# A change to a kernel

A Trainium2 kernel in raw Bass. Each change is traced through the code before it is run; then its result is given, and at the end why.

## The inputs

From the reference program:

~~~python
D_MODEL = 1024
BATCH = 1
SEQ = 256
DEPTH = 2
DEC_BATCH = 8
DEC_SEQ = 1
PAST_LEN = 1024
PAGE_SIZE = 128
N_A_LAYERS = DEPTH // 2
N_B_LAYERS = DEPTH - N_A_LAYERS
CHUNK = 128
D_SGU = 2 * D_MODEL
SGU_GROUPS = 8
SGU_GROUP_DIM = D_SGU // SGU_GROUPS
N_HEADS = 16
QK_NOPE_DIM = 128
QK_ROPE_DIM = 64
V_HEAD_DIM = 128
Q_LORA_RANK = 384
KV_LORA_RANK = 256
ROPE_THETA = 10000.0
D_FF = -(-8 * D_MODEL // (3 * 256)) * 256
ATTN_SCALE = (QK_NOPE_DIM + QK_ROPE_DIM) ** -0.5
EPS = 1e-6
Q_BLOCK = 128
kernel_name = "yoco_chunk_sgu_mla_decoder_step"
_drawn_inputs = setup_inputs
def setup_inputs(seed: int = 0) -> dict:
    key = jax.random.key(seed)
    ks = jax.random.split(key, 26)
    f32 = jnp.float32
    def w(k, shape, fan_in):
        return jax.random.normal(k, shape, f32) * fan_in ** -0.5
    def gain(k, shape):
        return 1.0 + 0.05 * jax.random.normal(k, shape, f32)
    n_pages = PAST_LEN // PAGE_SIZE
    n_used = DEC_BATCH * n_pages
    n_phys = n_used + max(1, n_used // 4)
    perm = jax.random.permutation(ks[3], n_phys)[:n_used]
    page_table = perm.reshape(DEC_BATCH, n_pages).astype(jnp.int32)
    return {
        "x_prompt": jax.random.normal(ks[0], (BATCH, SEQ, D_MODEL), f32),
        "x_sample": jax.random.normal(ks[1], (DEC_BATCH, DEC_SEQ, D_MODEL), f32),
        "cache_kv_latent": jax.random.normal(ks[2], (n_phys, PAGE_SIZE, KV_LORA_RANK), f32),
        "cache_k_rope": jax.random.normal(ks[4], (n_phys, PAGE_SIZE, QK_ROPE_DIM), f32),
        "page_table": page_table,
        "norm_mix": gain(ks[5], (DEPTH, D_MODEL)),
        "sgu_w_in": w(ks[6], (N_A_LAYERS, D_MODEL, 2 * D_SGU), D_MODEL),
        "sgu_v_norm": gain(ks[7], (N_A_LAYERS, D_SGU)),
        "sgu_w_s": 0.5 * w(ks[8], (N_A_LAYERS, SGU_GROUPS, CHUNK, CHUNK), CHUNK),
        "sgu_b_s": 1.0 + 0.1 * jax.random.normal(ks[9], (N_A_LAYERS, SGU_GROUPS, CHUNK), f32),
        "sgu_w_out": w(ks[10], (N_A_LAYERS, D_SGU, D_MODEL), D_SGU),
        "norm_ffn": gain(ks[11], (DEPTH, D_MODEL)),
        "ffn_w_in": w(ks[12], (DEPTH, D_MODEL, 2 * D_FF), D_MODEL),
        "ffn_w_out": w(ks[13], (DEPTH, D_FF, D_MODEL), D_FF),
        "kv_norm": gain(ks[14], (D_MODEL,)),
        "w_dkv": w(ks[15], (D_MODEL, KV_LORA_RANK + QK_ROPE_DIM), D_MODEL),
        "kv_latent_norm": gain(ks[16], (KV_LORA_RANK,)),
        "w_uk": w(ks[17], (KV_LORA_RANK, N_HEADS, QK_NOPE_DIM), KV_LORA_RANK),
        "w_uv": w(ks[18], (KV_LORA_RANK, N_HEADS, V_HEAD_DIM), KV_LORA_RANK),
        "w_dq": w(ks[19], (N_B_LAYERS, D_MODEL, Q_LORA_RANK), D_MODEL),
        "q_norm": gain(ks[20], (N_B_LAYERS, Q_LORA_RANK)),
        "w_uq": w(ks[21], (N_B_LAYERS, Q_LORA_RANK, N_HEADS * (QK_NOPE_DIM + QK_ROPE_DIM)), Q_LORA_RANK),
        "w_o": w(ks[22], (N_B_LAYERS, N_HEADS * V_HEAD_DIM, D_MODEL), N_HEADS * V_HEAD_DIM),
        "final_norm": gain(ks[23], (D_MODEL,)),
    }
def setup_inputs(seed=0):
    import zlib
    import numpy as np
    out = dict(_drawn_inputs(seed))
    spreads = {}
    factors = {'q_norm': 8.0}
    for name, (base, spread) in spreads.items():
        noise = np.random.default_rng([zlib.crc32(name.encode()), seed]).standard_normal(out[name].shape)
        drawn = base * np.exp(spread * noise) if base else spread * noise
        out[name] = __import__('jax').numpy.asarray(drawn.astype(out[name].dtype))
    for name, factor in factors.items():
        out[name] = (out[name] * factor).astype(out[name].dtype)
    return out
~~~

## The kernel

This version passes the check below. Parts that the changes do not touch are left out, as marked.

~~~python
from contextlib import ExitStack
import numpy as np
import concourse.bass as bass
from concourse import mybir
F32 = mybir.dt.float32
F32R = mybir.dt.float32r
I32 = mybir.dt.int32
ACT = mybir.ActivationFunctionType
ALU = mybir.AluOpType
AX = mybir.AxisListType.X
P = 128
D = 1024
NP_, NS = 256, 8
T = NP_ + NS
KD = D // P
# ... lines 16 to 25 left out
KQ = QR // P
# ... lines 27 to 35 left out
BLK = 8
SLAB = BLK * P
RING = 4
AHEAD = 3
# ... lines 40 to 42 left out
STAGES = {}
_s = _n = 0
for _name, _chunks, _slabs in (("v", KS, KS), ("u", KS, KS), ("so", KD, 2 * KD), ("fi0", 0, 2 * KF),
                               ("fo0", KD, FO * KD), ("dq", KQ, KQ), ("kv", 3, 3), ("qa", 0, 3 * PAIRS * KQ // BLK), ("pr", 0, PAIRS),
                               ("wo", KD, 2 * KD), ("fi1", 0, 2 * KF), ("fo1", KD, FO * KD)):
    STAGES[_name] = (_s, _n)
    _s += _slabs
    _n += _chunks
SLABS = _s
NORMS = [("mix0", D, KD), ("v", DS, KS), ("ffn0", D, KD), ("mix1", D, KD), ("q", QR, KQ), ("lat", LAT, KL),
         ("ffn1", D, KD), ("final", D, KD)]
NQ = {name: q for q, (name, _, _) in enumerate(NORMS)}
# ... lines 55 to 60 stand in the diff
            eng.wait_ge(sem, c + k * i)
    else:
        eng.wait_ge(sem, i * k + c if k else c)
def build(nc, xT, w_stream, w_uv, gains, v_gain, lat_gain, q_gain, wsT, ws00_in, bs, cosT, sinT, w_ukT, pages, table,
          y_out, c_out, kr_out, v_out):
    with ExitStack() as ctx:
        def sb(name, shape, dt=F32, c=ctx):
            return c.enter_context(nc.sbuf_tensor(name, shape, dt))
        def sem(name):
            return ctx.enter_context(nc.semaphore(name))
        ps = ctx.enter_context(nc.psum_tensor("ps", [P, 8, 512], F32))
        raw = sb("raw", [P, RING, SLAB])
        whi = sb("whi", [P, RING, SLAB], F32R)
        wlo = sb("wlo", [P, RING, SLAB], F32R)
        h = sb("h", [P, KD, T])
        xhi = sb("xhi", [P, KD, T], F32R)
        xlo = sb("xlo", [P, KD, T], F32R)
        ident = sb("ident", [P, P])
        ones = sb("ones", [P, P])
# ... lines 80 to 86 left out
        gn = sb("gn", [P, 6, KD, 1])
# ... lines 88 to 91 left out
        G = {"mix0": 0, "mix1": 1, "ffn0": 2, "ffn1": 3, "kv": 4, "final": 5}
# ... lines 93 to 142 left out
        def parts(x):
            x = x.rearrange("p a b -> p (a b)")
            return (x[:, 0:3 * T].rearrange("p (a b) -> p a b", a=3),
                    x[:, 0:2 * NP_].rearrange("p (a b) -> p a b", a=2),
                    x[:, 3 * T:3 * T + 6 * P].rearrange("p (a b) -> p a b", a=2),
                    x[:, 3 * T + 6 * P:3 * T + 6 * P + 2 * NP_].rearrange("p (a b) -> p a b", a=2))
        cqhi, vhi, pthi, khi = parts(xhi[:])
        cqlo, vlo, ptlo, klo = parts(xlo[:])
# ... lines 151 to 169 left out
        lw = room(NS, 4 * H).rearrange("p (j h) -> p j h", j=4)
        l4, ll, rr, wn, mn, nsn = (room(NS, H) for _ in range(6))
        wt = room(NS, P).rearrange("p (j h) -> p j h", j=4)
        wnd = room(NS, NS * H).rearrange("p (s h) -> p s h", s=NS)
        nst = room(NS, NS * H).rearrange("p (s h) -> p s h", s=NS)
        cNs = room(NS, LAT)
        selw = room(P, NS * H).rearrange("p (s h) -> p s h", s=NS)
        ols = room(P, KL * H * NS).rearrange("p (c h s) -> p c h s", c=KL, h=H)
# ... lines 178 to 184 stand in the diff
        pages_ready = [sem(f"pages_ready{r}") for r in range(BUFS)]
        v_saved, ckr_saved, y_saved = map(sem, ("v_saved", "ckr_saved", "y_saved"))
        const_done, wsm_done = map(sem, ("const_done", "wsm_done"))
        hi_ready, lo_ready, slab_used = map(sem, ("hi_ready", "lo_ready", "slab_used"))
        psum_read = sem("psum_read")
        sq_done, acc_done, sum_done, root_done, norm_step, rms_ready = map(
            sem, ("sq_done", "acc_done", "sum_done", "root_done", "norm_step", "rms_ready"))
        xhi_done, xlo_done = map(sem, ("xhi_done", "xlo_done"))
        gelu_done, wshi_done, wslo_done, vsr_done, vs_done, vt_done, vthi_done, vtlo_done = map(
            sem, ("gelu_done", "wshi_done", "wslo_done", "vsr_done", "vs_done", "vt_done", "vthi_done", "vtlo_done"))
        mix_done, mixr_done, mbs_done, gt_done, ghi_done, glo_done = map(
            sem, ("mix_done", "mixr_done", "mbs_done", "gt_done", "ghi_done", "glo_done"))
        mbc_done, gsc_done, usc_done = map(sem, ("mbc_done", "gsc_done", "usc_done"))
        silu_done, act_done, ahi_done, alo_done = map(sem, ("silu_done", "act_done", "ahi_done", "alo_done"))
        swap_done, cqr_done, lat_done, cqs_done, cqhi_done, cqlo_done, krs_done, krsin_done, krswap_done, krsum_done, kr_done, krz_done, krhi_done, krlo_done = map(
            sem, ("swap_done", "cqr_done", "lat_done", "cqs_done", "cqhi_done", "cqlo_done", "krs_done", "krsin_done", "krswap_done", "krsum_done", "kr_done", "krz_done", "krhi_done",
                  "krlo_done"))
        gqs_done, c_done, ct_done, cthi_done, ctlo_done, zero_done = map(
            sem, ("gqs_done", "c_done", "ct_done", "cthi_done", "ctlo_done", "zero_done"))
        q_done, qnhi_done, qlow_done, rope_cos, rope_sin, rope_swap, qr_done, qrhi_done, qrlo_done = map(
            sem, ("q_done", "qnhi_done", "qlow_done", "rope_cos", "rope_sin", "rope_swap", "qr_done", "qrhi_done", "qrlo_done"))
        qns_done, qrs_done, qsr_done, ql_done, qla_done, qlb_done, qlt_done, qsla_done, qslb_done = map(
            sem, ("qns_done", "qrs_done", "qsr_done", "ql_done", "qla_done", "qlb_done", "qlt_done", "qsla_done",
                  "qslb_done"))
        k_done, khi_done, klo_done, vhi_done, vlo_done = map(
            sem, ("k_done", "khi_done", "klo_done", "vhi_done", "vlo_done"))
        sc_done, max_done, nm_done, exp_done, ri_done, pn_done, pt_done, pthi_done, ptlo_done = map(
            sem, ("sc_done", "max_done", "nm_done", "exp_done", "ri_done", "pn_done", "pt_done", "pthi_done", "ptlo_done"))
        pv_done, ohi_done, olo_done = map(sem, ("pv_done", "ohi_done", "olo_done"))
        ssc_done, snm_done, sexp_done, spt_done, ptc_done, spv_done, os_done = map(
            sem, ("ssc_done", "snm_done", "sexp_done", "spt_done", "ptc_done", "spv_done", "os_done"))
        new_done, nst_done, nsn_done, cns_done, wz_done, mn_done, dd_done, ww_done, sum_step, wt_done = map(
            sem, ("new_done", "nst_done", "nsn_done", "cns_done", "wz_done", "mn_done", "dd_done", "ww_done",
                  "sum_step", "wt_done"))
        wnd_done, wtt_done, selw_done, ol_done, olc_done, olt_done, ols_done, uvs_done, ov_done, ovt_done, ohis_done, olos_done = map(
# ... lines 220 to 226 stand in the diff
        WO_S = STAGES["wo"][0]
        MID = (0, 2, 3, 4, 6, 7, None, None)
        END = (1, None, None, 5, None, None, None, None)
        JOIN = 5
        def wait_query(e, x):
            if (KQ * x + KQ - 1) % BLK == BLK - 1:
                e.wait_ge(slab_used, QA_S + (KQ * x + KQ) // BLK)
            else:
                e.wait_ge(q_done, x + 1 - (x + 1) // BLK)
        def kr_ready(e):
            e.wait_ge(kr_done, 1)
        def turned_bank(p):
            return ps[:, 5 if p % 2 else 3, 0:T]
        def key_views(bank):
            return ps[:, bank, :].rearrange("p (b k) -> p b k", b=2)
# ... lines 242 to 257 stand in the diff
            sp.dma_start(wsraw[:], wsT).then_inc(sgu_in, 16)
            sp.dma_start(bsb[:].rearrange("p g t -> p (g t)"), bs).then_inc(sgu_in, 16)
            sp.dma_start(ws00[:].rearrange("p g o -> p (g o)"), ws00_in).then_inc(sgu_in, 16)
            sp.dma_start(cosb[:], cosT).then_inc(rope_in, 16)
            sp.dma_start(sinb[:], sinT).then_inc(rope_in, 16)
            sp.dma_start(gl[:].rearrange("p k o -> p (k o)"), lat_gain).then_inc(rope_in, 16)
            sp.dma_start(gq[:].rearrange("p k o -> p (k o)"), q_gain).then_inc(rope_in, 16)
            sp.dma_start(tab[:], table).then_inc(tab_in, 16)
            def load_page(s, g):
                at = sp.value_load(tab[0:1, s * PAGES + g:s * PAGES + g + 1], min_val=0, max_val=PHYS - 1)
                sp.dma_start(pg[:, s % BUFS, g, :], pages[at]).then_inc(pages_ready[s % BUFS], 16)
# ... lines 269 to 271 left out
            f0 = STAGES["fi0"][0]
            for c in range(RING, f0 + 2 * RING):
                load(c)
            sp.wait_ge(tab_in, 16)
            sp.wait_ge(slab_used, f0)
# ... lines 277 to 282 left out
            sp.wait_ge(slab_used, QA_S)
            sp.dma_start(ukT, w_ukT).then_inc(uk_in, 16)
            for c in range(QA_S + 2 * RING, PR_S + 6):
                load(c)
            sp.wait_ge(ql_done, 2)
            load_pages(2)
            load(PR_S + 6)
            for s in range(3, NS):
                sp.wait_ge(spv_done, s - 2)
# ... lines 292 to 294 left out
            sp.wait_ge(spv_done, NS - 2)
            sp.dma_start(uvraw, w_uv).then_inc(uv_in, 16)
            for c in range(PR_S + 9, SLABS):
                load(c)
            for m in range(0, KD, 2):
                sp.wait_ge(y_done, m + 2)
                sp.dma_start(y_out[:, m:m + 2, :], h[:, m:m + 2, :]).then_inc(y_saved, 16)
            sp.wait_ge(y_saved, 16 * KD // 2)
        @block.gpsimd
        def _(pool):
            def splits(first, last):
                def one(c, i=0, k=0):
                    wait(pool, hi_ready, c + 1, i, k)
                    pool.tensor_tensor(wlo[:, c % RING, :], raw[:, c % RING, :], whi[:, c % RING, :].bitcast(F32),
                                       ALU.subtract).then_inc(lo_ready, 1)
                n = (last - first) // RING
                if n > 1:
                    with pool.Fori(0, n) as i:
                        for c in range(RING):
                            one(first + c, i, RING)
                    first += n * RING
                for c in range(first, last):
                    one(c)
            pool.memset(ones[:], 1.0).then_inc(const_done, 1)
            pool.memset(eps[:], EPS).then_inc(const_done, 1)
            pool.memset(one[:], 1.0).then_inc(const_done, 1)
            pool.memset(ident[:], 0.0).then_inc(const_done, 1)
            pool.memset(mask[:], 0.0).then_inc(const_done, 1)
            pool.memset(off_diag[:], 0.0).then_inc(const_done, 1)
            pool.memset(on_diag[:], 1.0).then_inc(const_done, 1)
            pool.memset(strips[:], 0.0).then_inc(const_done, 1)
            pool.wait_ge(const_done, 8)
            pool.affine_select(out=ident[:], in_=ident[:], compare_op=ALU.not_equal, fill=1.0, base=0,
                               pattern=[[-1, P]], channel_multiplier=1).then_inc(const_done, 1)
# ... lines 329 to 340 stand in the diff
                pool.affine_select(out=on_diag[:], in_=on_diag[:], compare_op=ALU.is_ge, fill=0.0, base=0,
                                   pattern=[[-sign, NS], [0, H]], channel_multiplier=sign).then_inc(const_done, 1)
                pool.wait_ge(const_done, 13 if sign == 1 else 15)
            for j in range(4):
# ... lines 345 to 357 stand in the diff
            splits(STAGES["dq"][0] + AHEAD, QA_S + 2 * RING)
            pool.wait_ge(ct_done, 1)
            pool.dma_start(c_out, cT[:]).then_inc(ckr_saved, 16)
            kr_ready(pool)
            pool.dma_start(kr_out, kr[0:ROPE, :]).then_inc(ckr_saved, 16)
            splits(QA_S + 2 * RING, SLABS)
            pool.wait_ge(v_saved, 16)
            pool.wait_ge(ckr_saved, 32)
        @block.scalar
        def _(act):
            def split(c, i=0, k=0):
                if isinstance(i, int) and c + k * i >= SLABS:
                    return
                wait(act, raw_ready[c % RING], 16 * (c // RING + 1), i, 16 * k // RING)
                wait(act, slab_used, c - RING + 1, i, k)
                act.activation(whi[:, c % RING, :], raw[:, c % RING, :], ACT.Copy).then_inc(hi_ready, 1)
            def square(q, m, src, i=0, k=0):
                wait(act, acc_done, ACC0[q] + (max(m - 1, 0) if isinstance(i, int) else m - 1), i, k)
                act.activation(sq[:, m % 2, :], src, ACT.Square).then_inc(sq_done, 1)
            tables = iter(range(2 * len(NORMS) + 1))
            def table(function):
                at = next(tables)
                act.activation(idle[:, at:at + 1], one[:], function)
            def root(name, then=None):
                q = NQ[name]
                act.wait_ge(sum_done, q + 1)
                wait(act, rms_ready, q)
                act.activation(yr[:], ps[:, 4, 0:T], ACT.Abs_reciprocal_sqrt, bias=eps[:, 0:1],
                               scale=1.0 / NORMS[q][1]).then_inc(root_done, 1)
                if then:
                    table(then)
            def prepare(name, m, i=0, k=0):
# ... lines 390 to 392 left out
                    gained(name, at)
                else:
                    act.wait_ge(sq_done, SQ0[NQ[name]] + m + 1)
                    act.activation(h[:, at, :], h[:, at, :], ACT.Copy, scale=gn[:, G[name], at, :]).then_inc(hg_done, 1)
            def gained(name, at):
                act.activation(xhi[:, at, :], h[:, at, :], ACT.Copy,
                               scale=gn[:, G[name], at, :]).then_inc(xhi_done, 1)
# ... lines 400 to 439 stand in the diff
                if not isinstance(i, int) or u_ > 1:
                    vt_hi(u_ - 2, i)
            for u_ in range(4):
                v_chunk(u_, 0)
            with act.Fori(1, KS // 4) as i:
                for u_ in range(4):
                    v_chunk(u_, i)
            for u_ in range(KS - 2, KS):
                vt_hi(u_, 0)
            def gelu_u(u_, i):
                wait(act, psum_read, KS + u_ + 1, i, 4)
                wait(act, gt_done, u_ - 3, i, 4)
                act.activation(u[:, u_ % 4, :], tt[:, u_ % 2, :], ACT.Gelu_apprx_tanh).then_inc(gelu_done, 1)
            gelu_u(0, 0)
            q = NQ["v"]
            table(ACT.Abs_reciprocal_sqrt)
            act.wait_ge(sum_done, q + 1)
            act.activation(yv[:], ps[:, 4, 0:NS + 2], ACT.Abs_reciprocal_sqrt, bias=eps[:, 0:1], scale=1.0 / DS).then_inc(root_done, 1)
            split(KS + 1 + AHEAD)
            def mixing_high(half):
                for c in range(2):
                    act.activation(wshi[:, c, 4 * half:4 * half + 4], wsraw[:, 4 * half:4 * half + 4], ACT.Copy,
                                   scale=Rv[:, NS + c:NS + c + 1]).then_inc(wshi_done, 1)
# ... lines 463 to 465 left out
            table(ACT.Gelu_apprx_tanh)
            gelu_u(1, 0)
            split(KS + 2 + AHEAD)
            mixing_high(1)
            gelu_u(2, 0)
            def u_chunk(u_, i, ahead=True):
# ... lines 472 to 475 left out
                act.activation(ghi[:, i * 4 + u_, :], ps[:, 4 + u_ % 4, 0:T], ACT.Copy).then_inc(ghi_done, 1)
# ... lines 477 to 494 left out
            def ffn_in(layer):
                s0, n0 = STAGES[f"fi{layer}"]
                A0 = KF * layer
                def pair(w, i):
# ... lines 499 to 504 left out
                    act.activation(ahi[:, i * 2 + w, :], ps[:, (n0 + 2 * w + 1) % BANKS, 0:T],
                                   ACT.Copy).then_inc(ahi_done, 1)
# ... lines 507 to 532 left out
            for d in range(KQ):
                act.wait_ge(cqs_done, d + 1)
                act.activation(cqhi[:, d, :], ps[:, d, 0:T], ACT.Copy, scale=gq[:, d, :]).then_inc(cqhi_done, 1)
# ... lines 536 to 545 left out
            def queries(p, done):
                done = splits_up_to(QA_S + KQ * 3 * p // BLK + AHEAD + 1, done)
                for e in range(2):
                    x = 3 * p + 1 + e
                    done = splits_up_to(QA_S + KQ * x // BLK + AHEAD + 1, done)
# ... lines 551 to 554 left out
            done = queries(0, QA_S + AHEAD)
# ... lines 556 to 562 left out
            done = queries(1, done)
            table(ACT.Exp)
            for g in range(1, PAIRS // 2):
                turned_queries(2 * g - 2)
                turned_queries(2 * g - 1)
                done = queries(2 * g, done)
# ... lines 569 to 572 left out
                done = queries(2 * g + 1, done)
# ... lines 574 to 600 left out
            def sample_turned(s):
                act.wait_ge(spt_done, s + 1)
                act.wait_ge(spv_done, s)
                act.activation(pT, key_views(6)[:, :, 0:P], ACT.Copy).then_inc(ptc_done, 1)
            def sample_out(s):
                act.wait_ge(spv_done, s + 1)
                act.activation(os_[:, s, :], ps[:, 7, 0:LAT], ACT.Copy).then_inc(os_done, 1)
            keys_high(0)
            act.wait_ge(ql_done, 1)
            act.activation(qlt[:, 0:2, :], key_views(6), ACT.Copy).then_inc(qla_done, 1)
            for p in range(PAIRS):
                exponentials(p, 0)
                if p == 0:
                    act.wait_ge(qlt_done, 1)
                    act.activation(qsl[:, 0].rearrange("p s (g j) -> p s g j", j=4),
                                   ps[:, 6, :].rearrange("p (g j s) -> p s g j", g=4, j=4)[:, 0:NS],
                                   ACT.Copy).then_inc(qsla_done, 1)
# ... lines 618 to 620 left out
                if p == PAIRS - 1:
                    act.wait_ge(uvs_done, 1)
                    act.activation(ov, ps[:, 6, :], ACT.Copy).then_inc(ov_done, 1)
# ... lines 624 to 626 left out
                if p == JOIN + 1:
                    act.wait_ge(ol_done, 1)
                    act.activation(olt, ps[:, 7, :], ACT.Copy).then_inc(olc_done, 1)
# ... lines 630 to 635 left out
                else:
                    act.wait_ge(ovt_done, 1)
                    act.activation(ohi[:, :, NP_:T], ps[:, 4, :].rearrange("p (h s) -> p h s", h=H)[:, :, 0:NS],
                                   ACT.Copy).then_inc(ohis_done, 1)
# ... lines 640 to 655 left out
        def _(dve):
            def lo_of(out, full, hi):
                return dve.tensor_tensor(out, full, hi.bitcast(F32), ALU.subtract)
# ... lines 659 to 672 left out
            def refined(q, square, y, R):
                dve.wait_ge(root_done, q + 1)
                n = NORMS[q][1]
                dve.scalar_tensor_tensor(out=square, in0=square, scalar=n * EPS, in1=y, op0=ALU.add,
                                         op1=ALU.mult).then_inc(norm_step, 1)
                dve.wait_ge(norm_step, STEPS * q + 1)
                dve.scalar_tensor_tensor(out=square, in0=square, scalar=-0.5 / n, in1=y, op0=ALU.mult,
                                         op1=ALU.mult).then_inc(norm_step, 1)
                dve.wait_ge(norm_step, STEPS * q + 2)
                dve.scalar_tensor_tensor(out=R, in0=square, scalar=1.5, in1=y, op0=ALU.add,
                                         op1=ALU.mult).then_inc(rms_ready, 1)
                dve.wait_ge(rms_ready, q + 1)
            def scaled(out, n, R, i=0, k=0, src=None):
                return dve.tensor_tensor(out, ps[:, n % BANKS, 0:T], R[:], ALU.mult).then_inc(psum_read, 1)
# ... lines 687 to 689 left out
                if name != "final":
                    gained(name, m, at, i, k)
            def gained(name, m, at, i=0, k=0):
                per = 2 if name == "mix1" else 1
                for z, (gain, hi, lo) in enumerate(((name, xhi, xlo), ("kv", x2hi, x2lo))[:per]):
                    wait(dve, xhi_done, X0[name] + per * m + z + 1, i, per * k)
                    dve.scalar_tensor_tensor(out=lo[:, at, :], in0=h[:, at, :], scalar=gn[:, G[gain], at, :],
                                             in1=hi[:, at, :].bitcast(F32), op0=ALU.mult,
# ... lines 698 to 716 stand in the diff
            def vt_lo(u_, i):
                at = i * 4 + u_
                wait(dve, vthi_done, u_ + 1, i, 4)
                lo_of(vtlo[:, at].rearrange("p a b -> p (a b)"), ps[:, 6 + u_ % 2, 0:NP_],
                      vthi[:, at].rearrange("p a b -> p (a b)")).then_inc(vtlo_done, 1)
            def v_chunk(u_, i):
                wait(dve, slab_used, u_ + 1, i, 4)
                wait(dve, gelu_done, u_ - 1, i, 4)
                scaled(tt[:, u_ % 2, :], u_, Ra)
                if not isinstance(i, int) or u_ > 0:
                    add_square(NQ["v"], u_ - 1, i, 4)
                if not isinstance(i, int) or u_ > 1:
# ... lines 729 to 735 left out
            def scaled_u(u_, i):
                wait(dve, slab_used, KS + u_ + 1, i, 4)
# ... lines 738 to 744 left out
            def mixing_low(half):
                g = slice(4 * half, 4 * half + 4)
                for c in range(2):
                    dve.wait_ge(wshi_done, 2 * half + c + 1)
                    dve.scalar_tensor_tensor(out=wslo[:, c, g], in0=wsraw[:, g], scalar=Rv[:, NS + c:NS + c + 1],
                                             in1=wshi[:, c, g].bitcast(F32), op0=ALU.mult,
                                             op1=ALU.subtract).then_inc(wslo_done, 1)
# ... lines 752 to 754 left out
            dve.tensor_tensor(vs[:], vsr[:], Rv[:, 0:NS].unsqueeze(1).broadcast_to([P, KS, NS]),
                              ALU.mult).then_inc(vs_done, 1)
            dve.wait_ge(vs_done, 1)
            dve.tensor_tensor(vs[:], vs[:], gv[:].broadcast_to([P, KS, NS]), ALU.mult).then_inc(vs_done, 1)
            dve.wait_ge(vs_done, 2)
            by_group = lambda x: x.rearrange("p (g a) s -> p g (a s)", g=GROUPS)
            dve.tensor_tensor(by_group(mbs[:]), by_group(vs[:]), ws00[:].broadcast_to([P, GROUPS, 2 * NS]),
                              ALU.mult).then_inc(mbs_done, 1)
# ... lines 763 to 767 left out
            def gate(u_, i):
# ... lines 769 to 771 left out
                dve.tensor_copy(ps[:, bank, NP_:T], mbs[:, at, :]).then_inc(mbc_done, 1)
                mixed = ps[:, bank, 0:NP_].rearrange("p (a t) -> p a t", a=2)
                dve.scalar_tensor_tensor(out=mixed, in0=mixed, scalar=gv[:, at, :],
                                         in1=bsb[:, i * 2 + u_ // 2, :].unsqueeze(1).broadcast_to([P, 2, P]),
                                         op0=ALU.mult, op1=ALU.add).then_inc(mixr_done, 1)
# ... lines 777 to 779 left out
                dve.tensor_tensor(ps[:, bank, 0:T], ps[:, bank, 0:T], u[:, u_ % 4, :], ALU.mult).then_inc(gt_done, 1)
            def u_chunk(u_, i, ahead=True):
# ... lines 782 to 786 left out
                lo_of(glo[:, at, :], ps[:, 4 + u_ % 4, 0:T], ghi[:, at, :]).then_inc(glo_done, 1)
# ... lines 788 to 796 left out
            def residual(stage, name, per):
                s0, n0 = STAGES[stage]
                def chunk(m, i, k):
                    at = i * k + m if k else m
                    wait(dve, slab_used, s0 + per * (m + 1), i, per * k)
# ... lines 802 to 806 left out
            def ffn_in(layer):
                s0, n0 = STAGES[f"fi{layer}"]
                A0 = KF * layer
                def pair(w, i):
                    g = ps[:, (n0 + 2 * w) % BANKS, 0:T]
                    up = ps[:, (n0 + 2 * w + 1) % BANKS, 0:T]
                    wait(dve, slab_used, s0 + 2 * w + 1, i, 4)
                    dve.tensor_tensor(g, g, Ra[:], ALU.mult).then_inc(gsc_done, 1)
                    wait(dve, slab_used, s0 + 2 * w + 2, i, 4)
                    dve.tensor_tensor(up, up, Ra[:], ALU.mult).then_inc(usc_done, 1)
# ... lines 817 to 995 left out
            def differences():
# ... lines 997 to 1009 left out
                dve.tensor_tensor(dd[:, 0:4, :], mn.unsqueeze(1).broadcast_to([NS, 4, H]), maxima,
                                  ALU.subtract).then_inc(dd_done, 1)
                dve.tensor_tensor(dd[:, 4, :], mn, nsn, ALU.subtract).then_inc(dd_done, 1)
            def weights():
                dve.wait_ge(ww_done, 1)
                dve.tensor_tensor(lw, sums, ww[:, 0:4, :], ALU.mult).then_inc(sum_step, 1)
# ... lines 1016 to 1023 left out
                dve.tensor_tensor(wt[:, :, 0:H], ww[:, 0:4, :], rr.unsqueeze(1).broadcast_to([NS, 4, H]),
                                  ALU.mult).then_inc(wt_done, 1)
                dve.tensor_tensor(wn, ww[:, 4, :], rr, ALU.mult).then_inc(sum_step, 1)
                dve.wait_ge(sum_step, 5)
                dve.tensor_tensor(wnd, on_diag[:], wn.unsqueeze(1).broadcast_to([NS, NS, H]), ALU.mult).then_inc(wnd_done, 1)
            def spread():
                dve.wait_ge(wtt_done, 1)
                dve.tensor_tensor(selw, strips[:].unsqueeze(1).broadcast_to([P, NS, H]),
                                  ps[:, 5, 3 * P:3 * P + NS].unsqueeze(2).broadcast_to([P, NS, H]),
                                  ALU.mult).then_inc(selw_done, 1)
            for p in range(PAIRS):
# ... lines 1035 to 1053 left out
                else:
                    dve.wait_ge(ohis_done, 1)
                    lo_of(olo[:, :, NP_:T], ps[:, 4, :].rearrange("p (h s) -> p h s", h=H)[:, :, 0:NS],
                          ohi[:, :, NP_:T]).then_inc(olos_done, 1)
# ... lines 1058 to 1070 left out
            for m in range(0, KD, 2):
                dve.wait_ge(hg_done, m + 2)
                dve.tensor_tensor(h[:, m:m + 2, :], h[:, m:m + 2, :], Ra[:].unsqueeze(1).broadcast_to([P, 2, T]),
                                  ALU.mult).then_inc(y_done, 2)
        @block.tensor
        def _(pe):
# ... lines 1077 to 1080 left out
            def main(c, n, blocks, rhs, i=0, ks=0, kn=0, ready=None, part=None, bank_free=True, bank=None):
                if bank_free and (not part or part[0] == 0):
                    wait(pe, psum_read, n - BANKS + 1, i, kn)
                out = ps[:, n % BANKS if bank is None else bank, 0:T]
                for b in range(*part or (blocks,)):
                    s, j = c + b // BLK, b % BLK
                    if j == 0:
                        wait(pe, lo_ready, s + 1, i, ks)
                    if ready:
                        ready(b)
                    w = slice(j * P, j * P + P)
                    last = passes(out, whi[:, s % RING, w], wlo[:, s % RING, w], *rhs(b), b == 0, b == blocks - 1)
                    if j == BLK - 1 or b == blocks - 1:
                        last.then_inc(slab_used, 1)
            def norm_sum(name):
                q = NQ[name]
                wait(pe, rms_ready, q)
                pe.wait_ge(acc_done, ACC0[q] + NORMS[q][2])
                pe.matmul(ps[:, 4, 0:T], ones[:], total[:], start=True, stop=True).then_inc(sum_done, 1)
            x_of = lambda b: (xhi[:, b, :], xlo[:, b, :])
            def x_ready(name, per=1, off=0):
                return lambda b: pe.wait_ge(xlo_done, X0[name] + per * b + off + 1)
            def turn_v(u_, i):
                wait(pe, gelu_done, u_ + 1, i, 4)
                wait(pe, vtlo_done, u_ - 1, i, 4)
# ... lines 1106 to 1111 stand in the diff
                pe.wait_ge(xlo_done, b + 1)
# ... lines 1113 to 1118 stand in the diff
            pe.wait_ge(lo_ready, 1)
            for b in range(KD // 2, KD):
                pe.wait_ge(xlo_done, b + 1)
# ... lines 1122 to 1132 stand in the diff
                for u_ in range(4):
                    main(u_, u_, KD, x_of, i, 4, 4)
                    turn_v(u_ - 2, i)
            def mix(u_, i):
                wait(pe, glo_done, u_ - 3, i, 4)
                g = i * 2 + u_ // 2
                at = i * 4 + u_
                for c in range(2):
# ... lines 1141 to 1143 left out
            main(KS, KS, KD, x_of)
# ... lines 1145 to 1149 left out
            pe.matmul(ps[:, 4, 0:NS], ones[:], total[:, NP_:T], start=True, stop=True)
            for c in range(2):
                last = pe.matmul(ps[:, 4, NS + c:NS + c + 1], total[:, c * P:c * P + P], ones[:, 0:1], start=True, stop=True)
            last.then_inc(sum_done, 1)
            main(KS + 1, KS + 1, KD, x_of)
            main(KS + 2, KS + 2, KD, x_of)
            def u_chunk(u_, i):
                main(KS + u_ + 3, KS + u_ + 3, KD, x_of, i, 4, 4)
                if isinstance(i, int) and u_ == 0:
                    pe.wait_ge(vtlo_done, KS)
                    pe.wait_ge(wslo_done, 2)
                if isinstance(i, int) and u_ == KS // 2:
# ... lines 1162 to 1209 left out
            for e in range(3):
                main(s0 + e, n0 + e, KD, lambda b: (x2hi[:, b, :], x2lo[:, b, :]),
                     ready=x_ready("mix1", 2, 1) if e == 0 else None, bank_free=False, bank=(6, 7, 3)[e])
                if e == 0:
                    norm_sum("q")
            def query_chunk(p, z):
# ... lines 1216 to 1222 left out
                for b in range(KQ):
                    at = KQ * x + b
                    s, j = QA_S + at // BLK, at % BLK
                    if j == 0:
                        pe.wait_ge(lo_ready, s + 1)
# ... lines 1228 to 1232 left out
                    if j == BLK - 1:
                        last.then_inc(slab_used, 1)
# ... lines 1235 to 1474 left out
            pe.matmul(ps[:, 4, 0:T], ones[:], sq[:, (KD - 1) % 2, :], start=False, stop=True).then_inc(sum_done, 1)
# ... lines 1476 to 1482 left out
def kernel(**inputs):
# ... lines 1484 to 1489 left out
    def ffn(layer):
        w = x["ffn_w_in"][layer]
        both = np.stack([_slabs(w[:, :FF], 1), _slabs(w[:, FF:], 1)], axis=1)
        return [both.reshape(-1, P, SLAB), _slabs(x["ffn_w_out"][layer], FO)]
    parts += ffn(0)
    parts.append(_slabs(x["w_dq"][0], 1))
    parts.append(_slabs(np.concatenate([x["w_dkv"], x["w_dkv"][:, LAT:]], axis=1), 1))
    w_uq = x["w_uq"][0].reshape(KQ, P, H, NOPE + ROPE)
    blocks = []
    for p in range(PAIRS):
        a, b = 2 * p, 2 * p + 1
        blocks.append(np.concatenate([w_uq[:, :, a, NOPE:], w_uq[:, :, b, NOPE:]], axis=-1))
        blocks += [w_uq[:, :, a, :NOPE], w_uq[:, :, b, :NOPE]]
    parts.append(np.concatenate(blocks).reshape(-1, BLK, P, P).transpose(0, 2, 1, 3).reshape(-1, P, SLAB))
    uk, uv = (x[w].reshape(KL, P, H, P).transpose(2, 0, 1, 3) for w in ("w_uk", "w_uv"))
    for p in range(PAIRS):
        a, b = 2 * p, 2 * p + 1
        slab = np.concatenate([uk[a], uk[b], np.stack([uv[a, 0], uv[b, 0], uv[a, 1], uv[b, 1]])])
        parts.append(slab.transpose(1, 0, 2).reshape(1, P, SLAB))
    parts.append(_slabs(x["w_o"][0], 2))
    parts += ffn(1)
    w_stream = np.concatenate(parts, axis=0)
    assert w_stream.shape[0] == SLABS
    rows = lambda g: np.ascontiguousarray(g.reshape(-1, P).T)
    gains = np.stack([x["norm_mix"][0], x["norm_mix"][1], x["norm_ffn"][0], x["norm_ffn"][1], x["kv_norm"],
                      x["final_norm"]])
    pos = np.concatenate([np.arange(NP_, dtype=f32), np.full(NS, PAST, f32)])
    inv = (THETA ** (-np.arange(0, ROPE, 2) / ROPE)).astype(f32)
# ... lines 1518 to 1524 stand in the diff
        "v_gain": rows(x["sgu_v_norm"][0]),
        "lat_gain": rows(x["kv_latent_norm"]),
        "q_gain": rows(x["q_norm"][0]),
        "wsT": x["sgu_w_s"][0].transpose(2, 0, 1),
        "ws00_in": np.broadcast_to(x["sgu_w_s"][0][:, 0, 0], (P, GROUPS)),
        "bs": np.broadcast_to(x["sgu_b_s"][0].reshape(-1), (P, GROUPS * P)),
        "cosT": np.concatenate([cos] * 4),
        "sinT": np.concatenate([sin, -sin] * 2),
        "w_ukT": x["w_uk"].transpose(2, 1, 0),
        "pages": np.concatenate(
            [x["cache_kv_latent"].reshape(PHYS, P, KL, P).transpose(0, 3, 2, 1).reshape(PHYS, P, LAT),
             x["cache_k_rope"].reshape(PHYS, 2, P // 2, ROPE).transpose(0, 1, 3, 2).reshape(PHYS, P, ROPE),
             x["cache_kv_latent"]], axis=-1),
        "table": x["page_table"].reshape(1, NS * PAGES),
    }
    arrays = {k: np.ascontiguousarray(a) for k, a in arrays.items()}
# ... lines 1541 to 1546 left out
    def tokens(a):
        return np.ascontiguousarray(a.transpose(2, 1, 0).reshape(a.shape[2], -1))
    y, c, v = tokens(r["y_out"]), tokens(r["c_out"]), tokens(r["v_out"])
    krot = np.ascontiguousarray(r["kr_out"].T)
    return (y[:NP_][None], y[NP_:][:, None], c[:NP_][None], krot[:NP_][None], c[NP_:][:, None], krot[NP_:][:, None],
            v[None, :, None])
~~~

## The check

Each version is built for the chip and then run in the instruction-level simulator with its race detector on. The run must end, and the outputs must be finite and agree with the reference within bounds. A version can fail by a data race, a semaphore race, a deadlock, NaN or inf, wrong values, a read of memory that it has not written, or a refusal by the build. The simulator fills memory that was never written with NaN and refuses most reads of bytes that still belong to an earlier tile.

## Change 1, to the kernel above

~~~diff
--- before.py
+++ after.py
@@ -55,6 +55,7 @@
 ACC0 = [sum(n for _, _, n in NORMS[:q]) for q in range(len(NORMS))]
 SQ0 = [sum(n for _, _, n in NORMS[:q]) for q in range(len(NORMS))]
 STEPS = 2
+WARM = 12
 def wait(eng, sem, c, i=0, k=0):
     if isinstance(i, int):
         if c + k * i > 0:
@@ -178,7 +179,7 @@
         ov = room(P, 4 * P)
         olt = room(P, 2 * LAT)
         raw_ready = [sem(f"raw_ready{r}") for r in range(RING)]
-        raw_first, hi_first, lo_first, xg_done = map(sem, ("raw_first", "hi_first", "lo_first", "xg_done"))
+        raw_first, hi_first, lo_first, xg_done, xga_done = map(sem, ("raw_first", "hi_first", "lo_first", "xg_done", "xga_done"))
         h_in = [sem(f"h_in{q}") for q in range(KD // 2)]
         gains_in, sgu_in, rope_in, uk_in, uv_in, tab_in = map(
             sem, ("gains_in", "sgu_in", "rope_in", "uk_in", "uv_in", "tab_in"))
@@ -220,7 +221,8 @@
             sem, ("wnd_done", "wtt_done", "selw_done", "ol_done", "olc_done", "olt_done", "ols_done", "uvs_done", "ov_done", "ovt_done",
                   "ohis_done", "olos_done"))
         y_done, hg_done = map(sem, ("y_done", "hg_done"))
-        XB = (6, 7, 4)
+        XB = (6, 7, 4, 5)
+        LATER = 11
         X0 = {"mix0": 0, "ffn0": KD, "mix1": 2 * KD, "ffn1": 4 * KD}
         QA_S, QA_N = STAGES["qa"]
         PR_S = STAGES["pr"][0]
@@ -242,16 +244,14 @@
         block = ctx.enter_context(nc.Block())
         @block.sync
         def _(sp):
-            xk = xT.rearrange("(k p) t -> p k t", p=P)
             def load(c, i=0, k=0):
                 wait(sp, lo_ready, c - RING + 1, i, k)
                 sp.dma_start(raw[:, c % RING, :], w_stream[i * k + c if k else c]).then_inc(raw_ready[c % RING], 16)
-            sp.dma_start(gn[:].rearrange("p g k o -> p (g k o)"), gains).then_inc(gains_in, 16)
             sp.dma_start(raw[:, 0, 0:SLAB // 2], w_stream[0][:, 0:SLAB // 2]).then_inc(raw_first, 16)
-            sp.dma_start(h[:, 0:2, :], xk[:, 0:2, :]).then_inc(h_in[0], 16)
-            sp.dma_start(raw[:, 0, SLAB // 2:SLAB], w_stream[0][:, SLAB // 2:SLAB]).then_inc(raw_ready[0], 16)
-            for q in range(1, KD // 2):
-                sp.dma_start(h[:, 2 * q:2 * q + 2, :], xk[:, 2 * q:2 * q + 2, :]).then_inc(h_in[q], 16)
+            for q in range(KD // 2):
+                sp.dma_start(h[:, 2 * q:2 * q + 2, :], xT[:, 2 * q:2 * q + 2, :]).then_inc(h_in[q], 16)
+                if q == 2:
+                    sp.dma_start(raw[:, 0, SLAB // 2:SLAB], w_stream[0][:, SLAB // 2:SLAB]).then_inc(raw_ready[0], 16)
             for c in range(1, RING):
                 load(c)
             sp.dma_start(gv[:].rearrange("p k o -> p (k o)"), v_gain).then_inc(sgu_in, 16)
@@ -329,12 +329,6 @@
             for at in (0, 2 * P):
                 pool.affine_select(out=mask[:, at:at + P], in_=mask[:, at:at + P], compare_op=ALU.is_ge, fill=NEG,
                                    base=0, pattern=[[-1, P]], channel_multiplier=1).then_inc(const_done, 1)
-            pool.wait_ge(hi_first, 1)
-            pool.tensor_tensor(wlo[:, 0, 0:SLAB // 2], raw[:, 0, 0:SLAB // 2], whi[:, 0, 0:SLAB // 2].bitcast(F32),
-                               ALU.subtract).then_inc(lo_first, 1)
-            pool.wait_ge(hi_ready, 1)
-            pool.tensor_tensor(wlo[:, 0, SLAB // 2:SLAB], raw[:, 0, SLAB // 2:SLAB],
-                               whi[:, 0, SLAB // 2:SLAB].bitcast(F32), ALU.subtract).then_inc(lo_ready, 1)
             for sign in (1, -1):
                 pool.affine_select(out=off_diag[:], in_=off_diag[:], compare_op=ALU.is_ge, fill=NEG, base=0,
                                    pattern=[[-sign, NS], [0, H]], channel_multiplier=sign).then_inc(const_done, 1)
@@ -345,13 +339,18 @@
                 pool.affine_select(out=strips[:], in_=strips[:], compare_op=ALU.not_equal, fill=1.0, base=-32 * j,
                                    pattern=[[-1, H]], channel_multiplier=1).then_inc(const_done, 1)
                 pool.wait_ge(const_done, 16 + j)
-            splits(1, AHEAD)
+            for c in range(2):
+                for half, (ready, done) in enumerate(((hi_first, lo_first), (hi_ready, lo_ready))):
+                    w = slice(half * SLAB // 2, (half + 1) * SLAB // 2)
+                    pool.wait_ge(ready, c + 1)
+                    pool.tensor_tensor(wlo[:, c, w], raw[:, c, w], whi[:, c, w].bitcast(F32), ALU.subtract).then_inc(done, 1)
+            splits(2, LATER)
             for z in range(4):
                 pool.tensor_copy(swap[:, 32 * z:32 * z + 32], ident[:, 32 * (z ^ 1):32 * (z ^ 1) + 32]).then_inc(swap_done, 1)
             pool.wait_ge(sgu_in, 64)
             pool.affine_select(out=wsraw[:], in_=wsraw[:], compare_op=ALU.is_ge, fill=0.0, base=0,
                                pattern=[[0, GROUPS], [1, P]], channel_multiplier=-1).then_inc(wsm_done, 1)
-            splits(AHEAD, STAGES["so"][0] + AHEAD)
+            splits(LATER, STAGES["so"][0] + AHEAD)
             pool.wait_ge(vs_done, 2)
             pool.dma_start(v_out, vs[:]).then_inc(v_saved, 16)
             splits(STAGES["so"][0] + AHEAD, STAGES["dq"][0] + AHEAD)
@@ -400,40 +399,56 @@
                 if name == "mix1":
                     act.activation(x2hi[:, at, :], h[:, at, :], ACT.Copy,
                                    scale=gn[:, G["kv"], at, :]).then_inc(xhi_done, 1)
+            act.dma_start(gn[:].rearrange("p g k o -> p (g k o)"), gains).then_inc(gains_in, 16)
             act.wait_ge(const_done, 4)
             table(ACT.Abs_reciprocal_sqrt)
             act.wait_ge(gains_in, 16)
+            def first_scaled(m):
+                act.wait_ge(h_in[m // 2], 16)
+                act.activation(ps[:, XB[m % 4], 0:T], h[:, m, :], ACT.Copy, scale=gn[:, G["mix0"], m, :]).then_inc(xga_done, 1)
             def first_high(m):
-                act.wait_ge(xg_done, m + 1)
-                act.activation(xhi[:, m, :], ps[:, XB[m % 3], 0:T], ACT.Copy).then_inc(xhi_done, 1)
-            act.wait_ge(raw_first, 16)
-            act.activation(whi[:, 0, 0:SLAB // 2], raw[:, 0, 0:SLAB // 2], ACT.Copy).then_inc(hi_first, 1)
+                if m in (1, 3):
+                    act.wait_ge(xga_done, m // 2 + 1)
+                else:
+                    act.wait_ge(xg_done, (1, 0, 2, 0, 3, 4, 5, 6)[m])
+                act.activation(xhi[:, m, :], ps[:, XB[m % 4], 0:T], ACT.Copy).then_inc(xhi_done, 1)
+            def first_split(c, half, ready, done):
+                act.wait_ge(ready, 16)
+                w = slice(half * SLAB // 2, (half + 1) * SLAB // 2)
+                act.activation(whi[:, c, w], raw[:, c, w], ACT.Copy).then_inc(done, 1)
+            first_split(0, 0, raw_first, hi_first)
+            act.wait_ge(zero_done, 1)
+            first_scaled(1)
             first_high(0)
             first_high(1)
-            act.wait_ge(raw_ready[0], 16)
-            act.activation(whi[:, 0, SLAB // 2:SLAB], raw[:, 0, SLAB // 2:SLAB], ACT.Copy).then_inc(hi_ready, 1)
-            for m in range(2, KD):
+            first_scaled(3)
+            first_high(2)
+            first_high(3)
+            first_split(0, 1, raw_ready[0], hi_ready)
+            for m in range(4, KD):
                 first_high(m)
-                if m == 4:
-                    split(1)
+            first_split(1, 0, raw_ready[1], hi_first)
+            first_split(1, 1, raw_ready[1], hi_ready)
             for m in range(KD):
                 act.wait_ge(h_in[m // 2], 16)
                 square(NQ["mix0"], m, h[:, m, :])
                 if m in (1, 5):
                     split(2 + m // 4)
-            root("mix0")
             split(AHEAD + 1)
-            table(ACT.Gelu_apprx_tanh)
+            root("mix0", ACT.Gelu_apprx_tanh)
             def vt_hi(u_, i):
                 wait(act, vt_done, u_ + 1, i, 4)
                 act.activation(vthi[:, i * 4 + u_].rearrange("p a b -> p (a b)"), ps[:, 6 + u_ % 2, 0:NP_],
                                ACT.Copy).then_inc(vthi_done, 1)
             def v_chunk(u_, i):
-                if not isinstance(i, int) or u_:
+                late = isinstance(i, int) and u_ == 1
+                if not late and (not isinstance(i, int) or u_):
                     split(u_ + AHEAD + 1, i, 4)
                 wait(act, psum_read, u_ + 1, i, 4)
                 wait(act, vt_done, u_ - 3, i, 4)
                 act.activation(v[:, u_ % 4, :], tt[:, u_ % 2, :], ACT.Gelu_apprx_tanh).then_inc(gelu_done, 1)
+                if late:
+                    split(u_ + AHEAD + 1)
                 wait(act, gelu_done, u_ + 1, i, 4)
                 act.activation(vsr[:, i * 4 + u_, :], v[:, u_ % 4, NP_:T], ACT.Copy).then_inc(vsr_done, 1)
                 square(NQ["v"], u_, v[:, u_ % 4, :], i, 4)
@@ -698,19 +713,25 @@
                                              op1=ALU.subtract).then_inc(xlo_done, 1)
             dve.memset(ps[:, 5:8, T:512], 0.0).then_inc(zero_done, 1)
             dve.wait_ge(gains_in, 16)
+            def first_scaled(m):
+                dve.wait_ge(h_in[m // 2], 16)
+                if m > 3:
+                    dve.wait_ge(xlo_done, m - 3)
+                dve.tensor_scalar(ps[:, XB[m % 4], 0:T], h[:, m, :], gn[:, G["mix0"], m, :], None,
+                                  ALU.mult).then_inc(xg_done, 1)
             def first_low(m):
                 dve.wait_ge(xhi_done, m + 1)
-                lo_of(xlo[:, m, :], ps[:, XB[m % 3], 0:T], xhi[:, m, :]).then_inc(xlo_done, 1)
-            for m in range(KD):
-                if m % 2 == 0:
-                    dve.wait_ge(h_in[m // 2], 16)
-                if m > 2:
-                    dve.wait_ge(xlo_done, m - 2)
-                dve.tensor_scalar(ps[:, XB[m % 3], 0:T], h[:, m, :], gn[:, G["mix0"], m, :], None,
-                                  ALU.mult).then_inc(xg_done, 1)
-                if m:
-                    first_low(m - 1)
+                lo_of(xlo[:, m, :], ps[:, XB[m % 4], 0:T], xhi[:, m, :]).then_inc(xlo_done, 1)
+            first_scaled(0)
+            first_low(0)
+            first_scaled(2)
+            first_low(1)
+            for m in range(4, KD):
+                first_scaled(m)
+                first_low(m - 2)
+            first_low(KD - 2)
             first_low(KD - 1)
+            dve.wait_ge(xlo_done, KD)
             for m in range(KD):
                 add_square(NQ["mix0"], m)
             inverse_root("mix0", Ra)
@@ -1106,6 +1127,11 @@
                 for c in range(2):
                     last = pe.transpose(ps[:, 6 + u_ % 2, c * P:c * P + P], v[:, u_ % 4, c * P:c * P + P], ident[:])
                 last.then_inc(vt_done, 1)
+            def busy(times):
+                for _ in range(times):
+                    pe.matmul(ps[:, 3, 0:P], ones[:], ones[:], start=True, stop=True)
+            pe.wait_ge(const_done, 1)
+            busy(WARM)
             pe.wait_ge(const_done, 9)
             pe.wait_ge(hi_first, 1)
             for b in range(KD // 2):
@@ -1113,6 +1139,7 @@
                 w = slice(b * P, b * P + P)
                 pe.matmul(ps[:, 0, 0:T], whi[:, 0, w], xhi[:, b, :], start=b == 0, stop=False)
                 pe.matmul(ps[:, 0, 0:T], whi[:, 0, w], xlo[:, b, :], start=False, stop=False)
+                busy(2 if b < 3 else 0)
             pe.wait_ge(lo_first, 1)
             for b in range(KD // 2):
                 pe.matmul(ps[:, 0, 0:T], wlo[:, 0, b * P:b * P + P], xhi[:, b, :], start=False, stop=False)
@@ -1122,11 +1149,25 @@
                 w = slice(b * P, b * P + P)
                 last = passes(ps[:, 0, 0:T], whi[:, 0, w], wlo[:, 0, w], *x_of(b), False, b == KD - 1)
             last.then_inc(slab_used, 1)
-            main(1, 1, KD, x_of)
-            main(2, 2, KD, x_of, part=(0, KD // 2))
-            norm_sum("mix0")
-            main(2, 2, KD, x_of, part=(KD // 2, KD))
-            main(3, 3, KD, x_of)
+            def high_first(c, before=None):
+                if before:
+                    norm_sum(before)
+                halves = ((hi_first, lo_first), (hi_ready, lo_ready))
+                for half, (ready, _) in enumerate(halves):
+                    pe.wait_ge(*((ready, 2) if c == 1 else (hi_ready, c + 1)))
+                    for b in range(4 * half, 4 * half + 4):
+                        w = slice(b * P, b * P + P)
+                        pe.matmul(ps[:, c, 0:T], whi[:, c, w], xhi[:, b, :], start=b == 0, stop=False)
+                        pe.matmul(ps[:, c, 0:T], whi[:, c, w], xlo[:, b, :], start=False, stop=False)
+                for half, (_, ready) in enumerate(halves):
+                    pe.wait_ge(*((ready, 2) if c == 1 else (lo_ready, c + 1)))
+                    for b in range(4 * half, 4 * half + 4):
+                        last = pe.matmul(ps[:, c, 0:T], wlo[:, c, b * P:b * P + P], xhi[:, b, :], start=False,
+                                         stop=b == KD - 1)
+                last.then_inc(slab_used, 1)
+            high_first(1)
+            high_first(2)
+            high_first(3, "mix0")
             for u_ in range(2):
                 turn_v(u_, 0)
             with pe.Fori(1, KS // 4) as i:
@@ -1518,7 +1559,8 @@
     angle = (pos[None, :] * inv[:, None]).astype(f32)
     cos, sin = np.cos(angle).astype(f32), np.sin(angle).astype(f32)
     arrays = {
-        "xT": np.concatenate([x["x_prompt"].reshape(NP_, D), x["x_sample"].reshape(NS, D)]).T,
+        "xT": np.concatenate([x["x_prompt"].reshape(NP_, D), x["x_sample"].reshape(NS, D)]).T.reshape(KD, P, T).transpose(
+            1, 0, 2),
         "w_stream": w_stream,
         "w_uv": x["w_uv"].reshape(KL, P, H, P).transpose(1, 2, 0, 3).reshape(P, H * KL, P),
         "gains": gains.reshape(6, KD, P).transpose(2, 0, 1).reshape(P, 6 * KD),
~~~

### Trace

1. Hunks in order.
   - `WARM = 12`.
   - New semaphore `xga_done`.
   - `XB` grows to (6, 7, 4, 5), and `LATER = 11`.
   - SP: `gains` leaves this queue, `xT` arrives as [P, KD, T], and the second half of slab 0 loads after q == 2.
   - Pool: the slab 0 split moves later, slab 1 is also split in halves, and `splits` ranges become 2..11 and 11..35.
   - ACT: it loads `gn`, scales chunks 1 and 3 itself (`first_scaled`), and splits slabs 0 and 1 in halves. `split(AHEAD + 1)` goes before `root`, and `split(5)` goes after a gelu.
   - DVE: it scales only chunks 0, 2, 4..7 and adds a wait on `xlo_done` 8.
   - PE: `busy` writes bank 3, and `high_first` replaces `main` for slabs 1..3.
   - Host: `xT` is rearranged.

2. Input layout. The old `(k p) t -> p k t` view is now made on the host by `.T.reshape(KD, P, T).transpose(1, 0, 2)`, so element [p,k,t] is row k*128+p. `xT[:, 2 * q:2 * q + 2, :]` has shape [128,2,264], equal to the `h` slice. The final comprehension makes the array contiguous. The code that turns arrays into DRAM tensors is left out, and nothing printed contradicts the new shape. No printed line still uses `xk`.

3. Does `gn` arrive before its readers? ACT issues the DMA, incrementing `gains_in` by 16. ACT waits `gains_in` 16 before `first_scaled(1)`, and DVE waits for it before `first_scaled(0)`. The Trainium skill's DMA page makes a DMA from ACT a hardware-generated one, and it says the full 16 means the data has landed. Both readers are covered.

4. DVE order by hand: s0, l0, s2, l1, s4, l2, s5, l3, s6, l4, s7, l5, l6, l7.
   - `xg_done` values: s0=1, s2=2, s4=3, s5=4, s6=5, s7=6. The tuple `(1, 0, 2, 0, 3, 4, 5, 6)[m]` agrees.
   - `xga_done`: chunk 1 gives 1 and chunk 3 gives 2. `m // 2 + 1` gives 1 and 2.
   - ACT order: s1, h0, h1, s3, h2, h3, h4..h7, so `xhi_done` counts chunks 0..7 in order and `m + 1` is right in `first_low`.

5. Can two engines meet in a bank?
   - Chunk 0 is in bank 6, 1 in 7, 2 in 4, 3 in 5.
   - s4 reuses bank 6 after `xlo_done` 1 (l0). s5 reuses 7 after 2 (l1). s6 reuses 4 after 3 (l2). s7 reuses 5 after 4 (l3). Each low waited for `xhi_done`, so ACT's read is finished too.
   - ACT's own writes to banks 7 and 5 could meet `dve.memset(ps[:, 5:8, T:512], 0.0)`, which touches those banks. `act.wait_ge(zero_done, 1)` stands before `first_scaled(1)` and covers chunk 3 as well. The collision is closed.

6. Read after write on one engine. ACT h1 reads bank 7, which ACT itself wrote; `act.wait_ge(xga_done, 1)` comes between them, and value 2 does so for h3. DVE l0 reads what s0 wrote; the chain `xg_done` 1, h0, `xhi_done` 1 orders it. The same chain holds for l2 and l4..l7. Chunks 1 and 3 reach DVE through `xhi_done` 2 and 4, both later than the ACT write.

7. Is there a cycle between ACT and DVE? h0 needs s0. s2 follows l0, which needs h0. h2 needs s2. l1 needs h1, whose operand ACT made. s4 needs l0. h4 needs s4, and l2 needs h2, which ACT has already passed. h7 needs s7, which needs `xlo_done` 4. l3 needs h3. Every wait is on earlier work. `first_split(0, 1, ...)` waits only for a DMA with no wait in front of it.

8. Slab halves. `half * SLAB // 2` gives 0 and 512, then 512 and 1024.
   - Slab 0: `hi_first` 1, `hi_ready` 1. Slab 1: both 2. Pool waits 1, 1, 2, 2 in the same order and gives `lo_first` 1, `lo_ready` 1, `lo_first` 2, `lo_ready` 2.
   - Both ACT waits for slab 1 use `raw_ready[1]` at 16. Could load(5) supply those counts? It waits `lo_ready` 2, which comes after both splits, so no. load(4) waits `lo_ready` 1 in the same way, and `raw_ready[0]` got its first 16 from the half load.

9. Pool ranges. `splits(2, 11)`: n=2, Fori handles 2..9, then 10. `splits(11, 35)`: n=6, 11..34, with a step of 4 keeping each slot. No slab is lost. `wsm_done` now follows slab 10; its consumers sit in the mixing part, after the v stage. `sgu_in` comes from DMAs issued before load(4), so the wait for 64 cannot hold slabs back in a loop. The `const_done` waits 8, 13, 15, 16.. are unchanged, and the removed block increments none of them.

10. PE `busy`. `ones` is Pool's first memset, and `const_done` 1 is its increment; all these increments are Pool's own in sequence. The operands are F32 in SBUF and the output is 128 fp32 columns of bank 3. Does it disturb the open group in bank 0? The PSUM page of the Trainium skill limits the clear of the start matmul to its own bank, so bank 0 keeps its bits. Nobody reads bank 3 until `high_first(3)` overwrites it with start at b=0, in PE order.

11. `high_first`.
    - c=1: waits `hi_first` 2, `hi_ready` 2, `lo_first` 2, `lo_ready` 2. c=2: `hi_ready` 3, `lo_ready` 3. c=3: 4 and 4.
    - start is true only at b=0 of the high pass and stop at b=7 of the low pass; 16 plus 8 matmuls form the three products, as slab 0 does.
    - All of `xlo` was waited for up to 8 in slab 0. One `slab_used` increment per slab gives 2, 3, 4.

12. Norm and later splits. PE's `norm_sum("mix0")` needs `acc_done` 8 and writes bank 4. DVE's add_squares follow `dve.wait_ge(xlo_done, KD)`, so l6's read of bank 4 is finished. Slabs 2 and 3 are split at squares 1 and 5, which wait for DVE only. `split(4)` waits `slab_used` 1 and `raw_ready[0]` 32, both reachable before the root. `root` passes the Gelu table, so the iterator is consumed equally often.

13. v chunks: u_=0 has no split, u_=1 does `split(5)` after its gelu, u_=2 and 3 do 6 and 7, and the loop begins at 8. The chunk 1 gelu needs only slab 1. PE reaches slab 4 after turn_v(1), which needs `gelu_done` 2, while slab 4 is already split. Slab 5 follows that gelu, and no cycle forms.

14. Weighing. No fault emerged. The riskiest new access is ACT's write to banks 7 and 5 beside DVE's memset; `act.wait_ge(zero_done, 1)` closes it, and the `xlo_done` m-3 waits close the reuse. The forecast is a pass, with a small remainder for the undisplayed lines.

Verdict before the run: it passes the check (chance of passing: 90 in 100).

### Result

The version passed the check. It also gave the right result on a Trainium2 chip.

## Why change 1 passed

A near version failed with a data race:

~~~text
PsumBankConflict: PSUM bank conflict (core 0): Activation WRITE(ps) and the earlier DVE WRITE(ps) both use PSUM bank 7, partitions 0-31, and nothing orders them: the earlier instruction is DVE instruction #1 and engine Activation is only synchronized with DVE instructions through #0.
Prior Instruction I-3001 : DVE Memset out=[dt.float32@ps_set+2824:[[4096, 128], [512, 3], [1, 248]]] mode=Const constant=0  update:S[zero_done]++1
Current Instruction I-1637 : ACT Activation wait:S[h_in0]>=16 out=[dt.float32@ps_set+3584:[[4096, 128], [1, 264]]] in=[dt.float32@h_set+264:[[2112, 128], [1, 264]], 0, dt.float32@gn_set+1:[[48, 128], [1, 1]], 0] func=ActivationFunctionType.Copy  update:S[xga_done]++1
~~~

From that version to this one:

~~~diff
--- before.py
+++ after.py
@@ -418,4 +418,5 @@
                 act.activation(whi[:, c, w], raw[:, c, w], ACT.Copy).then_inc(done, 1)
             first_split(0, 0, raw_first, hi_first)
+            act.wait_ge(zero_done, 1)
             first_scaled(1)
             first_high(0)
~~~

The easiest place to break is ACT's new first write to PSUM. `first_scaled(1)` on ACT writes `ps[:, XB[m % 4], 0:T]`, which is bank 7, columns 0 to 263. DVE's `dve.memset(ps[:, 5:8, T:512], 0.0)` writes columns 264 to 511 of banks 5, 6 and 7. The bytes are disjoint but the bank is shared. The deciding rule is in the message and in the Trainium skill's PSUM page: two engines must be ordered per bank and 32-partition quadrant, not per address.

The line that keeps it right is `act.wait_ge(zero_done, 1)`, the only line that differs. Without it, the message pairs DVE Memset I-3001 (offset 2824 = 5*512 + 264) with ACT I-1637 (offset 3584 = 7*512), which waits only for `h_in0`. It says ACT was synchronised with DVE only through #0, while the memset is #1. The wait on `xg_done` in `first_high(0)` comes after this write, so it is too late for bank 7. In the kernel before the change, DVE made all these scaled writes itself, after its own memset, and ACT first touched the banks behind `xg_done`.

Reuse of the four banks is closed by `dve.wait_ge(xlo_done, m - 3)`, and ACT's own read-back by `xga_done`.

The trace in hindsight. The forecast was right. Step 5 decided it: it named ACT's writes beside the memset and the `zero_done` wait, which the near version's message confirms.

Step 13 is false in "The chunk 1 gelu needs only slab 1". It waits `psum_read` 2, so slabs 0 and 1 are used, and `scaled` multiplies by `Ra`, whose sum PE issues in `high_first(3, "mix0")`, after `high_first(2)`. Slab 2 is needed too; it is split at square 1, so no cycle forms.

Step 12 is false in "which wait for DVE only": `square` is preceded by `act.wait_ge(h_in[m // 2], 16)` as well, already met by then.

The result settles the doubts about left-out lines in steps 2 and 9: the array conversion and the consumers of `wsm_done`.

To carry over. When part of a PSUM job moves to another engine, check that engine's first access to each bank against every earlier access by the old engine, including memsets of other columns, and find a wait that stands before that first access.
